# A change to a kernel

A Trainium2 kernel in raw Bass. Each change is traced through the code before it is run; then its result is given, and at the end why.

## The inputs

From the reference program:

~~~python
D_MODEL = 1024
BATCH = 1
SEQ = 1024
DEPTH = 1
DEC_BATCH = 8
DEC_SEQ = 1
PAST_LEN = 8192
PAGE_SIZE = 128
MIX_WIDTH = D_MODEL
A_WIDTH = 3 * MIX_WIDTH // 8
A_HEADS = 4
A_HEAD_DIM = A_WIDTH // A_HEADS
CHUNK = 128
B_WIDTH = 3 * MIX_WIDTH // 8
B_BLOCKS = 8
B_BLOCK_DIM = B_WIDTH // B_BLOCKS
CONV_WIDTH = 4
LRU_C = 8.0
C_WIDTH = MIX_WIDTH - A_WIDTH - B_WIDTH
C_HEADS = 4
C_HEAD_DIM = C_WIDTH // C_HEADS
N_MEM = 256
IN_WIDTH = 3 * A_WIDTH + 2 * B_WIDTH + 2 * C_WIDTH
EPS = 1e-6
kernel_name = "hymba_gmlp_rglru_memxattn_step"
_drawn_inputs = setup_inputs
def setup_inputs(seed: int = 0) -> dict:
    key = jax.random.key(seed)
    ks = jax.random.split(key, 32)
    f32 = jnp.float32
    nrm = lambda k, s, sc: jax.random.normal(k, s, f32) * sc
    a_init = jax.random.uniform(ks[20], (DEPTH, B_WIDTH), f32, 0.9, 0.999)
    return {
        "x_prompt": nrm(ks[0], (BATCH, SEQ, D_MODEL), 1.0),
        "x_sample": nrm(ks[1], (DEC_BATCH, DEC_SEQ, D_MODEL), 1.0),
        "mem_prompt": nrm(ks[2], (BATCH, N_MEM, D_MODEL), 1.0),
        "cache_mem_k": nrm(ks[3], (DEPTH, DEC_BATCH, N_MEM, C_HEADS, C_HEAD_DIM), 1.0),
        "cache_mem_v": nrm(ks[4], (DEPTH, DEC_BATCH, N_MEM, C_HEADS, C_HEAD_DIM), 1.0),
        "state_conv": nrm(ks[5], (DEPTH, DEC_BATCH, CONV_WIDTH - 1, B_WIDTH), 1.0),
        "state_h": nrm(ks[6], (DEPTH, DEC_BATCH, B_WIDTH), 0.5),
        "g_pre": 1.0 + nrm(ks[7], (DEPTH, D_MODEL), 0.02),
        "g_post": 1.0 + nrm(ks[8], (DEPTH, D_MODEL), 0.02),
        "w_in": nrm(ks[9], (DEPTH, D_MODEL, IN_WIDTH), D_MODEL ** -0.5),
        "w_out": nrm(ks[10], (DEPTH, MIX_WIDTH, D_MODEL), MIX_WIDTH ** -0.5),
        "g_v": 1.0 + nrm(ks[11], (DEPTH, A_WIDTH), 0.02),
        "w_s": nrm(ks[12], (DEPTH, A_HEADS, CHUNK, CHUNK), CHUNK ** -0.5),
        "b_s": 1.0 + nrm(ks[13], (DEPTH, A_HEADS, CHUNK), 0.02),
        "w_conv": nrm(ks[14], (DEPTH, CONV_WIDTH, B_WIDTH), CONV_WIDTH ** -0.5),
        "b_conv": nrm(ks[15], (DEPTH, B_WIDTH), 0.01),
        "w_a": nrm(ks[16], (DEPTH, B_BLOCKS, B_BLOCK_DIM, B_BLOCK_DIM), B_BLOCK_DIM ** -0.5),
        "b_a": nrm(ks[17], (DEPTH, B_WIDTH), 0.01),
        "w_x": nrm(ks[18], (DEPTH, B_BLOCKS, B_BLOCK_DIM, B_BLOCK_DIM), B_BLOCK_DIM ** -0.5),
        "b_x": nrm(ks[19], (DEPTH, B_WIDTH), 0.01),
        "lru_lambda": jnp.log(a_init) - jnp.log1p(-a_init),
        "g_mem": 1.0 + nrm(ks[21], (DEPTH, D_MODEL), 0.02),
        "w_mk": nrm(ks[22], (DEPTH, D_MODEL, C_WIDTH), D_MODEL ** -0.5),
        "w_mv": nrm(ks[23], (DEPTH, D_MODEL, C_WIDTH), D_MODEL ** -0.5),
    }
def setup_inputs(seed=0):
    import zlib
    import numpy as np
    out = dict(_drawn_inputs(seed))
    spreads = {}
    factors = {'g_post': 38.735,
     'g_v': 25.641,
     'b_s': 45.084,
     'b_a': 22.797,
     'b_x': 8.0,
     'g_mem': 20.508,
     'cache_mem_k': 3.904,
     'cache_mem_v': 3.118}
    for name, (base, spread) in spreads.items():
        noise = np.random.default_rng([zlib.crc32(name.encode()), seed]).standard_normal(out[name].shape)
        drawn = base * np.exp(spread * noise) if base else spread * noise
        out[name] = __import__('jax').numpy.asarray(drawn.astype(out[name].dtype))
    for name, factor in factors.items():
        out[name] = (out[name] * factor).astype(out[name].dtype)
    return out
~~~

## The kernel

This version passes the check below. Parts that the changes do not touch are left out, as marked.

~~~python
from contextlib import ExitStack
import numpy as np
import concourse.bass as bass
from concourse import mybir
F = mybir.dt.float32
R = mybir.dt.float32r
ALU = mybir.AluOpType
ACT = mybir.ActivationFunctionType
AX = mybir.AxisListType
P = 128
DM = 1024
NT, NS = 1024, 8
TT = NT + NS
KT = DM // P
NG = 3
GN = TT // NG
NCH = NT // P
LASTC = TT - P
EPS = 1e-6
NM, MT = 256, 2
NH, HD = 4, 64
AH, AD = 4, 96
AW = AH * AD
LRU_C = 8.0
T_Q, T_GC, T_XB, T_V, T_GA, T_GB, T_U, N_TILES = 0, 2, 4, 7, 10, 13, 16, 19
ATT0 = 4
PAR = {}
_at = 0
for _name, _n in (("g_pre", 8), ("g_mem", 8), ("w_conv", 12), ("b_conv", 3), ("b_a", 3), ("b_x", 3),
                  ("lam", 3), ("st_conv", 72), ("st_h", 24), ("b_s", 4)):
    PAR[_name] = _at
# ... lines 32 to 37 stand in the diff
        self.eng, self.sem, self.base, self.k = eng, sem, 0, 0
    def mark(self, ins):
        ins.then_inc(self.sem, 1)
        self.k += 1
    def wait(self):
        self.eng.wait_ge(self.sem, self.base + self.k)
    def link(self, ins):
        self.mark(ins)
        self.wait()
def build(nc, d):
    with ExitStack() as ctx:
        def sb(name, shape, dt=F):
            return ctx.enter_context(nc.sbuf_tensor(name, shape, dt))
        def sem(name):
            return ctx.enter_context(nc.semaphore(name))
# ... lines 53 to 70 stand in the diff
        ssv, rstdv = sb("ssv", [P, 36]), sb("rstdv", [P, 36])
        mx, negm = sb("mx", [P, 4]), sb("negm", [P, 4])
        sums, rsum = sb("sums", [P, 4]), sb("rsum", [P, 4])
        nba, nsp, lt = sb("nba", [P, 3]), sb("nsp", [P, 3]), sb("lt", [P, 6, 3])
        qb = sb("qb", [P, 2, NS, NH])
        sy, ry = sb("sy", [P, 4]), sb("ry", [P, 2])
# ... lines 77 to 97 stand in the diff
            if n in (0, 1, 7):
                return w_stage[:, n % 7, :], 16
            return (wo_early[:, n - 2, :] if n < 6 else zT[:, 0, 0:DM]), 16
        def pc(name, i=0, n=1):
            return par[:, PAR[name] + i:PAR[name] + i + n]
        par_in, rows_in, gatew_in, wsT_in, memn_in = map(sem, (
            "par_in", "rows_in", "gatew_in", "wsT_in", "memn_in"))
        memT_in = [sem(f"memT_in{i}") for i in range(4)]
        wm_in = [sem(f"wm_in{i}") for i in range(4)]
        xT_in = [sem(f"xT_in{k}") for k in range(KT)]
        w_in = [sem(f"w_in{i}") for i in range(2)]
        x_in = [sem(f"x_in{i}") for i in range(2)]
        c_in = [sem(f"cache_in{i}") for i in range(6)]
        wo_in = [sem(f"wo_in{i}") for i in range(KT)]
        gpost_in = sem("gpost_in")
        y_stored = [sem(f"y_stored{i}") for i in range(2)]
        kv_stored, conv_stored, h_stored, vs_stored = map(sem, (
            "kv_stored", "conv_stored", "h_stored", "vs_stored"))
        const_set, w_masked, wlo_done, qc_done, xsq_done, whi_done, xhi_done = map(sem, (
# ... lines 117 to 127 stand in the diff
        ixc_done, gbm_done = sem("ixc_done"), sem("gbm_done")
        q_done = sem("q_done")
        y_half, ysq_half, y_last = map(sem, ("y_half", "ysq_half", "y_last"))
        vsq_done, vsum_done, vroot_done, vms_done, vr_done, vn_done = map(sem, (
            "vsq_done", "vsum_done", "vroot_done", "vms_done", "vr_done", "vn_done"))
        gasig_done, ga_done, gar_done = map(sem, ("gasig_done", "ga_done", "gar_done"))
        sp_done, mix_done, mT_done, a_done = map(sem, ("sp_done", "mix_done", "mT_done", "a_done"))
        decay_done, rest_done, root_b_done, scan_done, placed = map(sem, (
            "decay_done", "rest_done", "root_b_done", "scan_done", "placed"))
        gbsig_done, b_done = map(sem, ("gbsig_done", "b_done"))
        qb_done, s1c_done, s2_done, snegm_done, sp_exp, sp_norm, s3_done, s3c_done, cs_done = map(sem, (
# ... lines 139 to 147 left out
        def _(sp):
            def load_w(m, slot):
                sp.dma_start(w_stage[:, slot, :], d["w_tiles"][m]).then_inc(w_in[slot], 16)
            def load_cache(n):
                if n >= 6:
                    sp.wait_ge(cache_read, n - 5)
                src = d["kcT"][n] if n < NS else d["vc"][n - NS]
# ... lines 155 to 161 left out
            for i in range(4):
                kk = slice(2 * i, 2 * i + 2)
# ... lines 164 to 244 left out
            for n in range(2):
                half = slice(n * 512, (n + 1) * 512)
# ... lines 247 to 255 left out
        def _(pe):
# ... lines 257 to 262 left out
            def gemm(m, g, slot):
                if g == 0:
                    pe.wait_ge(wlo_done, m + 1)
                pe.wait_ge(z_used, m * 3 + (g - 2))
                for k in range(KT):
                    last = parts(g, slot, k, slice(g * GN, (g + 1) * GN))
                last.then_inc(z_done, 1)
            pe.wait_ge(wlo_done, 1)
            for k in range(KT):
                pe.wait_ge(xlo_done, k + 1)
                for g in range(NG):
                    last = parts(g, 0, k, slice(g * GN, (g + 1) * GN))
                    if k == KT - 1:
                        last.then_inc(z_done, 1)
# ... lines 277 to 290 stand in the diff
                src = probs[:, c * P:(c + 1) * P] if c < NCH else probsT[:, 0:P]
# ... lines 292 to 298 stand in the diff
                for mt in range(MT):
# ... lines 300 to 317 stand in the diff
                    for b in range(2):
                        pe.wait_ge(p_done, s * 4 + (2 + 2 * b))
                        for n in range(4):
                            last = pe.transpose(ps[:, 5 + b, n * P:(n + 1) * P],
# ... lines 322 to 340 stand in the diff
                for gate in range(2):
                    n = (j * 3 + g) * 2 + gate
                    if n >= 3:
                        pe.wait_ge(gate_used, n - 2)
# ... lines 345 to 347 left out
                    cols, bank = slice(g * GN, (g + 1) * GN), 3 + n % 3
# ... lines 349 to 351 left out
                    for x, kin in pairs:
                        if kin != j:
                            r, c = (slice(96, 128), slice(0, 32)) if kin < j else (slice(0, 32), slice(96, 128))
                            last = pe.matmul(ps[c, bank, 0:GN], gate_w[r, gate, x, c], mixT[r, 3 + kin, cols],
                                             start=False, stop=True, skip_group_check=True)
                    last.then_inc(gate_done, 1)
            def col0(c):
                return min(c * P, LASTC)
# ... lines 360 to 378 stand in the diff
                    for t in range(2):
                        last = pe.matmul(ps[:, 5, mt * 32 + n * NH:mt * 32 + (n + 1) * NH],
                                         cache_ring[:, n % 6, t * NM + mt * P:t * NM + (mt + 1) * P],
                                         qb[:, t, n, :], start=(t == 0), stop=(t == 1))
                last.then_inc(cache_read, 1)
            def sample_values(n):
                part = NS + n
                pe.wait_ge(c_in[part % 6], 16 * (part // 6 + 1))
                for t in range(2):
                    at = (t * NS + n) * NH
# ... lines 389 to 393 left out
            pe.wait_ge(qb_done, 4)
            for g in range(NG):
                gemm(13, g, 1)
# ... lines 397 to 402 stand in the diff
                if g == 0:
                    pe.wait_ge(s1c_done, 1)
                    for mt in range(MT):
# ... lines 406 to 420 stand in the diff
                    pe.wait_ge(sp_norm, 1)
                    pe.wait_ge(gate_used, 12)
                    for mt in range(MT):
                        last = pe.matmul(ps[:, 5, mt * 32:(mt + 1) * 32], p_s[:, mt * P:(mt + 1) * P],
                                         ident[0:32, 0:32], start=True, stop=True)
# ... lines 426 to 435 stand in the diff
            for g in range(NG):
                gemm(16, g, 0)
                gates(2, g)
            pe.wait_ge(a_done, 9)
# ... lines 440 to 449 left out
                        last = product(u, k, n, x)
                last.then_inc(y_done, 1)
# ... lines 452 to 463 stand in the diff
                    pe.wait_ge(y_used, i * 2 + (v + 1))
                    project(i * 2 + (v + 2), 1 - v)
# ... lines 466 to 472 left out
        def _(act):
            own = Tally(act, act_own)
            def split_w(m, slot, arrived):
                act.wait_ge(w_in[slot], arrived)
                if not isinstance(m, int) or m >= 2:
                    act.wait_ge(z_done, m * 3 + (-3))
                act.activation(w_hi[:, slot, :], w_stage[:, slot, :], ACT.Copy).then_inc(whi_done, 1)
            def split_tile(m):
                split_w(m, m % 2, 16 * (m // 2 + 1))
            act.wait_ge(lam_done, 1)
            act.activation(lt[:, 1, :], lt[:, 0, :], ACT.Exp, scale=-1.0).then_inc(elam_done, 1)
            split_tile(0)
            act.wait_ge(par_in, 16)
            for k in range(KT):
                if k == 6:
# ... lines 488 to 493 stand in the diff
            for c in range(9):
                act.wait_ge(x_in[c % 2], 16 * (c // 2 + 1))
                if c:
                    act.wait_ge(xsq_done, c)
                act.activation(probsT[:, 0:DM], x_ring[:, c % 2, 0:DM], ACT.Square,
                               accum_out=ssq[:, c:c + 1]).then_inc(xsq_done, 1)
# ... lines 500 to 504 left out
            act.wait_ge(kvp_done, 1)
            act.wait_ge(rep_done, 1)
            for mt in range(MT):
                act.activation(kv[:, mt, :], ps[:, 3 + mt, :], ACT.Copy, scale=rstd[:, 9 + mt:10 + mt]).then_inc(kv_done, 1)
# ... lines 509 to 535 stand in the diff
                    act.wait_ge(gate_done, n + 1)
                    act.activation(dst[:, g * GN:(g + 1) * GN], ps[:, 3 + n % 3, 0:GN], ACT.Sigmoid,
                                   bias=pc(bias, j)).then_inc(gate_used, 1)
            def decay(j):
                act.wait_ge(gate_used, 6 * (j + 1))
                act.wait_ge(placed, 2 * j)
                act.activation(s_th, s_r, ACT.Tanh, scale=nsp[:, j:j + 1]).then_inc(decay_done, 1)
                act.activation(s_a2, s_r, ACT.Exp, scale=lt[:, 5, j:j + 1]).then_inc(decay_done, 1)
                act.wait_ge(decay_done, 3 * j + 2)
                act.activation(s_r, s_r, ACT.Exp, scale=nsp[:, j:j + 1]).then_inc(decay_done, 1)
            def place(j):
# ... lines 547 to 549 left out
                act.activation(mixT[:, 3 + j, :], s_th, ACT.Copy).then_inc(placed, 1)
                act.activation(h_last[:, j, :], s_th[:, NT - 1:TT], ACT.Copy).then_inc(placed, 1)
            def root_b(j):
# ... lines 553 to 559 stand in the diff
            act.wait_ge(pTp_done, 16)
            act.wait_ge(qb_done, 4)
            act.wait_ge(conv_done, 3)
            act.wait_ge(conv_stored, 48)
            for g in range(NG):
                gate_sigmoids(0, g)
                for c in range(3 * g, 3 * g + 3):
                    act.wait_ge(vt_done, c + 1)
# ... lines 568 to 589 left out
            act.activation(p_s, ps[0:32, 5, 0:NM], ACT.Exp, bias=sst[:, 1:2], scale=HD ** -0.5,
                           accum_out=sst[:, 2:3]).then_inc(sp_exp, 1)
            gate_sigmoids(1, 1)
            gate_sigmoids(1, 2)
            place(0)
            split_tile(16)
# ... lines 596 to 602 stand in the diff
                act.wait_ge(gbm_done, g)
                act.activation(s_sig, zT[:, 8 + g, :], ACT.Sigmoid).then_inc(gbsig_done, 1)
# ... lines 605 to 611 left out
            def split_o(c0, slot):
                act.activation(o_hi[:, slot, :].rearrange("p (k n) -> p k n", k=KT),
                               mixT[:, :, bass.ds(c0, P)], ACT.Copy).then_inc(ohi_done, 1)
            def y_stats(c, u):
# ... lines 616 to 622 stand in the diff
            act.wait_ge(z_done, 3 * (N_TILES - 1))
            act.wait_ge(c_done, NCH)
            act.wait_ge(b_done, 3)
            act.wait_ge(z_used, 3 * (N_TILES - 1) + 1)
            split_o(0, 1)
            act.wait_ge(z_done, 3 * N_TILES)
            for n, k in enumerate(K_ORDER):
                act.wait_ge(wo_in[n], 16)
                act.activation(wo_hi[:, k, 0:DM], wo_source(n)[0], ACT.Copy).then_inc(wohi_done, 1)
# ... lines 632 to 641 left out
            act.wait_ge(y_done, 7)
            split_o(LASTC, 1)
# ... lines 644 to 650 stand in the diff
        @block.gpsimd
        def _(pool):
            own = Tally(pool, pool_own)
            def low_w(m, slot):
                pool.wait_ge(whi_done, m + 1)
                pool.tensor_tensor(w_lo[:, slot, :], w_stage[:, slot, :], w_hi[:, slot, :].bitcast(F),
                                   ALU.subtract).then_inc(wlo_done, 1)
            own.link(pool.memset(ident[:, :], 0.0))
            pool.affine_select(out=ident[:, :], in_=ident[:, :], compare_op=ALU.not_equal, fill=1.0, base=0,
                               pattern=[[-1, P]], channel_multiplier=1).then_inc(const_set, 1)
# ... lines 661 to 666 stand in the diff
            pool.affine_select(out=wsT[:, :, :], in_=wsT[:, :, :], compare_op=ALU.is_ge, fill=0.0, base=0,
                               pattern=[[0, AH], [1, P]], channel_multiplier=-1).then_inc(w_masked, 1)
            low_w(4, 0)
            pool.wait_ge(q_done, 3)
# ... lines 671 to 677 stand in the diff
                pool.tensor_tensor(s_i, s_i, mixT[:, 3 + j, :], ALU.mult).then_inc(ixc_done, 1)
            low_w(13, 1)
# ... lines 680 to 682 left out
            for q, (c0, n) in enumerate(((0, 4), (4, 4), (8, 1))):
                pool.wait_ge(vr_done, q + 1)
                pool.tensor_tensor(v_tok[:, c0:c0 + n, :], v_tok[:, c0:c0 + n, :],
                                   rows[:, 0:AW].unsqueeze(1).broadcast_to([P, n, AW]), ALU.mult).then_inc(vn_done, 1)
# ... lines 687 to 718 left out
        def _(dve):
# ... lines 720 to 734 left out
            for k in range(KT):
                dve.wait_ge(xhi_done, k + 1)
                dve.scalar_tensor_tensor(x_lo[:, k, :], mixT[:, k, :], pc("g_pre", k), x_hi[:, k, :].bitcast(F),
                                         ALU.mult, ALU.subtract).then_inc(xlo_done, 1)
            for g in range(NG):
                raw(0, g, zT[:, 0, grp(g)])
            for i in range(4):
                kk = slice(2 * i, 2 * i + 2)
# ... lines 743 to 748 stand in the diff
            own.link(dve.tensor_scalar(lt[:, 3, :], lt[:, 1, :], 2.0, None, ALU.add))
            own.link(dve.reciprocal(lt[:, 4, :], lt[:, 3, :]))
            own.link(dve.tensor_tensor(lt[:, 3, :], lt[:, 4, :], lt[:, 1, :], ALU.mult))
# ... lines 752 to 761 left out
            dve.tensor_scalar(ssq[:, :], ssq[:, :], 1.0 / DM, EPS, ALU.mult, ALU.add).then_inc(ms_done, 1)
            dve.wait_ge(root_done, 1)
            own.link(dve.reciprocal(rstd[:, :], rstd[:, :]))
            dve.tensor_copy(probs[:, 0:NT].rearrange("p (c n) -> p c n", c=NCH),
                            rstd[:, 0:NCH].unsqueeze(2).broadcast_to([P, NCH, P])).then_inc(rep_done, 1)
            dve.tensor_copy(probsT[:, 0:P], rstd[:, 8:9].broadcast_to([P, P])).then_inc(rep_done, 1)
            for g in range(NG):
# ... lines 769 to 778 stand in the diff
                for hh in range(2):
                    r = slice(hh * HD, (hh + 1) * HD)
                    dve.tensor_copy(qb[r, t, :, 2 * t + hh], zT[r, t, NT:TT]).then_inc(qb_done, 1)
            for j, sig in enumerate((probs, probsT)):
                dve.wait_ge(gcsig_done, j + 1)
                dve.tensor_tensor(mixT[:, 6 + j, :], mixT[:, 6 + j, :], sig[:, :], ALU.mult).then_inc(gc_done, 1)
            dve.wait_ge(gc_done, 2)
            def attend(m, s, c0, dst, between=(None,) * 3):
                for hh in range(2):
                    dve.wait_ge(sc_done, s * 2 + (hh + 1))
                    own.mark(dve.tensor_reduce(mx[:, 2 * hh:2 * hh + 2],
                                               ps[:, 3 + hh, :].rearrange("p (t n) -> p t n", t=2), AX.X, ALU.max))
                own.wait()
                dve.tensor_scalar(negm[:, :], mx[:, :], -HD ** -0.5, None, ALU.mult).then_inc(negm_done, 1)
# ... lines 793 to 815 stand in the diff
                def tap(back):
                    w = pc("w_conv", 4 * j + 3 - back)
# ... lines 818 to 821 left out
                def first():
                    dve.wait_ge(z_used, 3 * (T_XB + j + 1))
# ... lines 824 to 828 left out
                def third():
                    own.wait()
# ... lines 831 to 837 stand in the diff
                attend(i + ATT0, i, i * P,
                       lambda g: zf[:, bass.ds(i * TT + (2 * TT + g * GN), GN)])
                assert own.k == per
# ... lines 841 to 883 left out
            for g in range(NG):
# ... lines 885 to 893 left out
                for c in range(3 * g, 3 * g + 3):
# ... lines 895 to 899 left out
                    else:
# ... lines 901 to 903 left out
                        dve.tensor_tensor(vc, vc, rows[:, AW + 4:AW + 8].unsqueeze(2).broadcast_to([P, AH, AD]),
                                          ALU.add).then_inc(mix_done, 1)
            dve.wait_ge(gar_done, 3)
            for g in range(NG):
                evac(15, g, zT[:, 10, grp(g)])
                for c in range(3 * g, 3 * g + 3):
# ... lines 910 to 916 stand in the diff
            def times_u(m, g):
                out = mixT[:, m - T_U, grp(g)]
                dve.wait_ge(z_done, 3 * m + g + 1)
                dve.tensor_tensor(out, ps[:, g, 0:GN], out, ALU.mult).then_inc(z_used, 1)
            dve.wait_ge(a_done, 9)
# ... lines 922 to 945 left out
            for n, k in enumerate(K_ORDER):
                dve.wait_ge(wohi_done, n + 1)
                dve.tensor_tensor(wo_lo[:, k, 0:DM], wo_source(n)[0], wo_hi[:, k, 0:DM].bitcast(F),
                                  ALU.subtract).then_inc(wo_done, 1)
            dve.wait_ge(gpost_in, 16)
            def finish(c, u, stored):
                dve.wait_ge(ysq_done, c + 1)
                dve.tensor_scalar(sy[:, u:u + 1], sy[:, u:u + 1], 1.0 / DM, EPS, ALU.mult, ALU.add).then_inc(yms_done, 1)
                dve.wait_ge(yroot_done, c + 1)
# ... lines 955 to 961 stand in the diff
                finish(c, 1 - c, 0)
            base = own.base + own.k
            with dve.Fori(0, 3) as i:
# ... lines 965 to 970 left out
            dve.tensor_scalar(sy[:, 1:2], sy[:, 1:2], 1.0 / DM, EPS, ALU.mult, ALU.add).then_inc(yms_done, 1)
            dve.wait_ge(yroot_done, 9)
            own.link(dve.reciprocal(ry[:, 1:2], ry[:, 1:2]))
            dve.wait_ge(y_stored[1], 16 * 4)
# ... lines 975 to 981 stand in the diff
         "o_h": [P, 3, 1 + NS], "o_vs": [NS, AW]}
def kernel(**inputs):
# ... lines 984 to 994 left out
    cols = np.concatenate([w_in[:, cuts[n]:cuts[n] + P * t] for n, t in order], axis=1)
# ... lines 996 to 1011 left out
        "memT": tiles(a["mem_prompt"][0].T),
        "w_mem": tiles(np.concatenate([a["w_mk"][0], a["w_mv"][0]], axis=1)),
# ... lines 1014 to 1031 left out
    for name, shape in _OUTS.items():
# ... lines 1033 to 1038 left out
    hh = r["o_h"].transpose(1, 0, 2).reshape(AW, 1 + NS)
# ... lines 1040 to 1044 left out
~~~

## The check

Each version is built for the chip and then run in the instruction-level simulator with its race detector on. The run must end, and the outputs must be finite and agree with the reference within bounds. A version can fail by a data race, a semaphore race, a deadlock, NaN or inf, wrong values, a read of memory that it has not written, or a refusal by the build. The simulator fills memory that was never written with NaN and refuses most reads of bytes that still belong to an earlier tile.

## Change 1, to the kernel above

~~~diff
--- before.py
+++ after.py
@@ -32,6 +32,7 @@
     _at += _n
 N_PAR = _at
 K_ORDER = [3, 4, 5, 6, 7, 0, 1, 2]
+MIX_BANKS = (6, 7, 4)
 GATE_PAIRS = [(0, 0), (1, 0), (0, 1), (1, 1), (2, 1), (1, 2), (2, 2)]
 class Tally:
     def __init__(self, eng, sem):
@@ -53,18 +54,14 @@
         x_hi, x_lo = sb("x_hi", [P, KT, TT], R), sb("x_lo", [P, KT, TT], R)
         w_stage = sb("w_stage", [P, 2, DM])
         w_hi, w_lo = sb("w_hi", [P, 2, DM], R), sb("w_lo", [P, 2, DM], R)
-        mixT = sb("mixT", [P, KT, TT])
-        zT = sb("zT", [P, 11, TT])
         rstdB = sb("rstdB", [P, TT])
-        probs, probsT = sb("probs", [P, TT]), sb("probsT", [P, TT])
+        probs = sb("probs", [P, TT])
         kv = sb("kv", [P, MT, 512])
-        kT = sb("kT", [P, 2, NM])
-        x_ring = sb("x_ring", [P, 2, TT])
+        small_T = sb("small_T", [P, 2, 64])
         rows = sb("rows", [P, AW + 8])
         gate_w = sb("gate_w", [P, 2, len(GATE_PAIRS), P])
         wsT = sb("wsT", [P, AH, P])
         ident = sb("ident", [P, P])
-        q_chunk = sb("q_chunk", [P, 2, 2, P])
         attn = sb("attn", [P, NM])
         par = sb("par", [P, N_PAR])
         ssq, rstd = sb("ssq", [P, 11]), sb("rstd", [P, 11])
@@ -77,21 +74,47 @@
         sst = sb("sst", [32, 4])
         h_last = sb("h_last", [P, 3, NS + 1])
         ps = ctx.enter_context(nc.psum_tensor("ps", [P, 8, 512], F))
+        with nc.sbuf_tensor("mixT", [P, KT, TT], F) as mixT, \
+             nc.sbuf_tensor("zT", [P, 11, TT], F) as zT, \
+             nc.sbuf_tensor("x_ring", [P, 2, TT], F) as x_ring, \
+             nc.sbuf_tensor("probsT", [P, TT], F) as probsT:
+            pass
+        MIX0, Z0 = 0, KT * TT
+        XR0 = Z0 + 11 * TT
+        PT0 = XR0 + 2 * TT
+        filled = 0
+        def over(name, at, shape):
+            nonlocal filled
+            if at > filled:
+                sb(f"gap_{name}", [P, at - filled])
+            filled = at + int(np.prod(shape[1:]))
+            return sb(name, shape, R)
+        memT_hi = over("memT_hi", MIX0, [P, KT, NM])
+        w_mem_hi = over("w_mem_hi", MIX0 + 2 * TT, [P, KT, 512])
+        memT_lo = over("memT_lo", Z0 + 2 * TT, [P, KT, NM])
+        w_mem_lo = over("w_mem_lo", Z0 + 4 * TT, [P, KT, 512])
+        k_hh = over("k_hh", Z0 + 8 * TT, [P, 2, 2, NM])
+        q_st = over("q_st", Z0 + 8 * TT + 1024, [P, 2, 2, 2, P])
+        probsT_lo = over("probsT_lo", Z0 + 8 * TT + 2048, [P, 1024])
+        v_hl = over("v_hl", XR0, [P, MT, NH, 2 * HD])
+        k_lo = over("k_lo", XR0 + 1024, [P, 2, NM])
+        probsT_hi = over("probsT_hi", PT0, [P, 1024])
         zf = zT[:, :, :].rearrange("p a b -> p (a b)")
         memT = zf[:, 2 * TT:2 * TT + KT * NM].rearrange("p (k m) -> p k m", k=KT)
         w_mem = zf[:, 4 * TT:4 * TT + KT * 512].rearrange("p (k m) -> p k m", k=KT)
         mem_nat = zf[:, 8 * TT:8 * TT + MT * DM].rearrange("p (k m) -> p k m", k=MT)
+        xf = x_ring[:, :, :].rearrange("p a b -> p (a b)")
         v_tok = zf[:, TT:TT + 9 * AW].rearrange("p (c n) -> p c n", c=9)
-        v_sq = x_ring[:, :, :].rearrange("p a b -> p (a b)")[:, 0:4 * AW].rearrange("p (c n) -> p c n", c=4)
+        v_sq = xf[:, 0:4 * AW].rearrange("p (c n) -> p c n", c=4)
         cache_ring = zf[:, 5 * TT:5 * TT + 6 * 512].rearrange("p (c n) -> p c n", c=6)
         wo_early = zf[:, TT:TT + 4 * DM].rearrange("p (c n) -> p c n", c=4)
         y_out = zf[:, 5 * TT:5 * TT + 2 * DM].rearrange("p (c n) -> p c n", c=2)
         g_post = zf[:, 7 * TT:7 * TT + DM]
         s_r, s_i, s_th = zT[:, 0, :], probs[:, :], probsT[:, :]
         s_a2, s_sig = x_ring[:, 0, :], x_ring[:, 1, :]
-        sT_s = kT[:, 0, 0:64]
+        sT_s = small_T[:, 0, :]
         p_s = kv[0:32, 0, 0:NM]
-        pT_s = kT[:, 1, 0:64].rearrange("p (m n) -> p m n", m=2)
+        pT_s = small_T[:, 1, :].rearrange("p (m n) -> p m n", m=2)
         o_hi, o_lo = w_hi, w_lo
         wo_hi, wo_lo = x_hi, x_lo
         def wo_source(n):
@@ -117,11 +140,14 @@
             "const_set", "w_masked", "wlo_done", "qc_done", "xsq_done", "whi_done", "xhi_done"))
         xlo_done, memg_done, ms_done, root_done, rep_done, rstdB_done = map(sem, (
             "xlo_done", "memg_done", "ms_done", "root_done", "rep_done", "rstdB_done"))
-        kvp_done, kv_done, kTp_done, kT_done = map(sem, ("kvp_done", "kv_done", "kTp_done", "kT_done"))
+        kvp_done, kv_done, kTp_done, khi_done, klo_done, vhi_done, vlo_done = map(sem, (
+            "kvp_done", "kv_done", "kTp_done", "khi_done", "klo_done", "vhi_done", "vlo_done"))
+        mhi_done, mlo_done, wmhi_done, wmlo_done = map(sem, ("mhi_done", "mlo_done", "wmhi_done", "wmlo_done"))
+        qhi_done = sem("qhi_done")
         z_done, z_used, rstdp_done = map(sem, ("z_done", "z_used", "rstdp_done"))
         gcsig_done, gc_done = map(sem, ("gcsig_done", "gc_done"))
-        sc_done, negm_done, p_done, pTp_done, pTa_done, pTb_done = map(sem, (
-            "sc_done", "negm_done", "p_done", "pTp_done", "pTa_done", "pTb_done"))
+        sc_done, negm_done, p_done, pTp_done, pThi_done, pTlo_done = map(sem, (
+            "sc_done", "negm_done", "p_done", "pTp_done", "pThi_done", "pTlo_done"))
         pv_done, attn_done, attnT_done, c_done = map(sem, ("pv_done", "attn_done", "attnT_done", "c_done"))
         lam_done, elam_done, nsp_done, conv_done = map(sem, ("lam_done", "elam_done", "nsp_done", "conv_done"))
         gate_done, gate_used, vt_done, vt_used = map(sem, ("gate_done", "gate_used", "vt_done", "vt_used"))
@@ -277,14 +303,17 @@
             for g in range(NG):
                 gemm(1, g, 1)
             for k in range(KT):
-                pe.wait_ge(memg_done, k // 2 + 1)
-                pe.wait_ge(wm_in[k // 2], 16)
+                pe.wait_ge(mlo_done, k // 2 + 1)
+                pe.wait_ge(wmlo_done, k // 2 + 1)
                 for mt in range(MT):
-                    last = pe.matmul(ps[:, 3 + mt, :], memT[:, k, mt * P:(mt + 1) * P], w_mem[:, k, :],
-                                     start=(k == 0), stop=(k == KT - 1))
+                    for n, (a, w) in enumerate(((memT_hi, w_mem_hi), (memT_lo, w_mem_hi),
+                                                (memT_hi, w_mem_lo))):
+                        last = pe.matmul(ps[:, 3 + mt, :], a[:, k, mt * P:(mt + 1) * P], w[:, k, :],
+                                         start=(k == 0 and n == 0), stop=(k == KT - 1 and n == 2))
             last.then_inc(kvp_done, 1)
             for g in range(NG):
                 gemm(2, g, 0)
+            gemm(3, 0, 1)
             pe.wait_ge(rep_done, 2)
             pe.wait_ge(const_set, 1)
             for c in range(9):
@@ -292,7 +321,7 @@
                 last = pe.transpose(ps[:, 5 + c // 4, (c % 4) * P:(c % 4 + 1) * P], src, ident[:, :])
                 if c >= 7:
                     last.then_inc(rstdp_done, 1)
-            gemm(3, 0, 1)
+            gemm(3, 1, 1)
             pe.wait_ge(kv_done, 2)
             pe.wait_ge(rstdB_done, 3)
             for t in range(2):
@@ -300,18 +329,20 @@
                     last = pe.transpose(ps[:, 5, t * NM + mt * P:t * NM + (mt + 1) * P],
                                         kv[:, mt, t * P:(t + 1) * P], ident[:, :])
             last.then_inc(kTp_done, 1)
-            gemm(3, 1, 1)
             gemm(3, 2, 1)
-            pe.wait_ge(kT_done, 1)
+            pe.wait_ge(khi_done, 4)
+            pe.wait_ge(klo_done, 2)
             with pe.Fori(0, 4) as i:
                 for u in range(2):
                     m, s = i * 2 + (ATT0 + u), i * 2 + u
-                    pe.wait_ge(qc_done, s + 1)
+                    pe.wait_ge(qc_done, s * 2 + 2)
                     for t in range(2):
                         for hh in range(2):
                             rows_h = slice(hh * HD, (hh + 1) * HD)
-                            last = pe.matmul(ps[:, 3 + hh, t * NM:(t + 1) * NM], q_chunk[rows_h, u, t, :],
-                                             kT[rows_h, t, :], start=True, stop=True)
+                            out = ps[:, 3 + hh, t * NM:(t + 1) * NM]
+                            pe.matmul(out, q_st[:, u, hh, t, :], k_hh[:, hh, t, :], start=True, stop=False)
+                            last = pe.matmul(out, q_st[rows_h, u, hh, t, :], k_lo[rows_h, t, :],
+                                             start=False, stop=True)
                             if t == 1:
                                 last.then_inc(sc_done, 1)
                     gemm(m, 0, u)
@@ -322,19 +353,22 @@
                                                 probs[:, (4 * b + n) * P:(4 * b + n + 1) * P], ident[:, :])
                         last.then_inc(pTp_done, 1)
                     gemm(m, 1, u)
-                    pe.wait_ge(pTa_done, s + 1)
-                    pe.wait_ge(pTb_done, s + 1)
+                    pe.wait_ge(vlo_done, 1)
                     for h in range(NH):
+                        if h % 2 == 0:
+                            pe.wait_ge(pTlo_done, s * 2 + (h // 2 + 1))
                         for mt in range(MT):
-                            n = 2 * h + mt
-                            last = pe.matmul(ps[:, 7, h * HD:(h + 1) * HD], probsT[:, n * P:(n + 1) * P],
-                                             kv[:, mt, 256 + h * HD:256 + (h + 1) * HD],
-                                             start=(mt == 0), stop=(mt == 1))
+                            pT = slice((2 * h + mt) * P, (2 * h + mt + 1) * P)
+                            pe.matmul(ps[:, 7, h * 2 * HD:(h + 1) * 2 * HD], probsT_hi[:, pT], v_hl[:, mt, h, :],
+                                      start=(mt == 0), stop=(mt == 1), skip_group_check=True)
+                            last = pe.matmul(ps[:, 7, h * 2 * HD:h * 2 * HD + HD], probsT_lo[:, pT],
+                                             v_hl[:, mt, h, 0:HD], start=False, stop=True,
+                                             skip_group_check=True)
                     last.then_inc(pv_done, 1)
                     gemm(m, 2, u)
                     pe.wait_ge(attn_done, s + 1)
                     for t in range(2):
-                        last = pe.transpose(ps[:, 7, 256 + t * P:256 + (t + 1) * P],
+                        last = pe.transpose(ps[:, 7, t * P:(t + 1) * P],
                                             attn[:, t * P:(t + 1) * P], ident[:, :])
                     last.then_inc(attnT_done, 1)
             def gates(j, g):
@@ -360,19 +394,22 @@
             pe.wait_ge(conv_done, 3)
             pe.wait_ge(gatew_in, 16)
             pe.wait_ge(p_done, 32)
-            pe.wait_ge(pTa_done, 8)
-            pe.wait_ge(pTb_done, 8)
-            pe.wait_ge(c_done, 8)
+            pe.wait_ge(pTlo_done, 16)
+            def v_transpose(c):
+                if c == 1:
+                    pe.wait_ge(c_done, 8)
+                if c >= 2:
+                    pe.wait_ge(vt_used, c - 1)
+                for j in range(3):
+                    last = pe.transpose(ps[:, 6 + c % 2, j * P:(j + 1) * P],
+                                        zT[:, 5 + j, col0(c):col0(c) + P], ident[:, :])
+                last.then_inc(vt_done, 1)
             for g in range(NG):
                 gemm(12, g, 0)
+                v_transpose(3 * g)
+                v_transpose(3 * g + 1)
                 gates(0, g)
-                for c in range(3 * g, 3 * g + 3):
-                    if c >= 2:
-                        pe.wait_ge(vt_used, c - 1)
-                    for j in range(3):
-                        last = pe.transpose(ps[:, 6 + c % 2, j * P:(j + 1) * P],
-                                            zT[:, 5 + j, col0(c):col0(c) + P], ident[:, :])
-                    last.then_inc(vt_done, 1)
+                v_transpose(3 * g + 2)
             def sample_scores(n):
                 pe.wait_ge(c_in[n % 6], 16 * (n // 6 + 1))
                 for mt in range(MT):
@@ -397,6 +434,13 @@
                 pe.wait_ge(gate_used, 6)
                 for n in range(3 * g, min(3 * g + 3, NS)):
                     sample_scores(n)
+            def spatial(c):
+                pe.wait_ge(vn_done, c // 4 + 1)
+                pe.wait_ge(vt_used if c < 2 else mix_done, 9 if c < 2 else c - 1)
+                for h in range(AH):
+                    last = pe.matmul(ps[:, 6 + c % 2, h * AD:(h + 1) * AD], wsT[:, h, :],
+                                     v_tok[:, c, h * AD:(h + 1) * AD], start=True, stop=True)
+                last.then_inc(sp_done, 1)
             pe.wait_ge(w_masked, 1)
             for g in range(NG):
                 gemm(14, g, 0)
@@ -406,15 +450,11 @@
                         last = pe.matmul(ps[0:32, 5, mt * P:(mt + 1) * P], sT_s[:, mt * 32:(mt + 1) * 32],
                                          ident[:, :], start=True, stop=True)
                     last.then_inc(s2_done, 1)
+                spatial(3 * g)
+                spatial(3 * g + 1)
                 gates(1, g)
-                for c in range(3 * g, 3 * g + 3):
-                    if c < NCH:
-                        pe.wait_ge(vn_done, c // 4 + 1)
-                        pe.wait_ge(vt_used if c < 2 else mix_done, 9 if c < 2 else c - 1)
-                        for h in range(AH):
-                            last = pe.matmul(ps[:, 6 + c % 2, h * AD:(h + 1) * AD], wsT[:, h, :],
-                                             v_tok[:, c, h * AD:(h + 1) * AD], start=True, stop=True)
-                        last.then_inc(sp_done, 1)
+                if g < 2:
+                    spatial(3 * g + 2)
             for g in range(NG):
                 gemm(15, g, 1)
                 if g == 1:
@@ -426,10 +466,12 @@
                     last.then_inc(s3_done, 1)
                 for c in range(3 * g, 3 * g + 3):
                     pe.wait_ge(mix_done, 9)
-                    if c >= 2:
-                        pe.wait_ge(a_done, c - 1)
+                    if c >= 3:
+                        pe.wait_ge(a_done, c - 2)
+                    elif c == 2:
+                        pe.wait_ge(gate_used, 12)
                     for j in range(3):
-                        last = pe.transpose(ps[:, 6 + c % 2, j * P:(j + 1) * P],
+                        last = pe.transpose(ps[:, MIX_BANKS[c % 3], j * P:(j + 1) * P],
                                             v_tok[:, c, j * P:(j + 1) * P], ident[:, :])
                     last.then_inc(mT_done, 1)
             pe.wait_ge(s3c_done, 1)
@@ -452,12 +494,12 @@
             def product(u, k, n, x):
                 ok, cols = slice(k * P, (k + 1) * P), slice(n * 512, (n + 1) * 512)
                 for part, (o, w) in enumerate(((o_hi, wo_hi), (o_hi, wo_lo), (o_lo, wo_hi))):
-                    last = pe.matmul(ps[:, 2 * u + n, :], o[:, u, ok], w[:, k, cols],
+                    last = pe.matmul(ps[:, 3 * u + n, :], o[:, u, ok], w[:, k, cols],
                                      start=(x == 0 and part == 0), stop=(x == KT - 1 and part == 2))
                 return last
-            pe.wait_ge(z_used, 3 * N_TILES)
             pe.wait_ge(gate_used, 18)
             project(0, 1, first=True)
+            pe.wait_ge(z_used, 3 * N_TILES)
             project(1, 0)
             with pe.Fori(0, 3) as i:
                 for v in range(2):
@@ -488,6 +530,13 @@
                     split_tile(1)
                 act.wait_ge(xT_in[k], 16)
                 act.activation(x_hi[:, k, :], mixT[:, k, :], ACT.Copy, scale=pc("g_pre", k)).then_inc(xhi_done, 1)
+            act.wait_ge(xlo_done, KT)
+            for i in range(4):
+                kk = slice(2 * i, 2 * i + 2)
+                act.wait_ge(memg_done, i + 1)
+                act.activation(memT_hi[:, kk, :], memT[:, kk, :], ACT.Copy).then_inc(mhi_done, 1)
+                act.wait_ge(wm_in[i], 16)
+                act.activation(w_mem_hi[:, kk, :], w_mem[:, kk, :], ACT.Copy).then_inc(wmhi_done, 1)
             act.wait_ge(memn_in, 16)
             for mt in range(MT):
                 own.link(act.activation(probsT[:, 0:DM], mem_nat[:, mt, :], ACT.Square, accum_out=ssq[:, 9 + mt:10 + mt]))
@@ -509,27 +558,49 @@
             for b, (a, n) in enumerate(((0, 512), (0, 512), (P - NS, NS))):
                 act.wait_ge(rstdp_done, 1 + b // 2)
                 act.activation(rstdB[:, b * 512:b * 512 + n], ps[:, 5 + b, a:a + n], ACT.Copy).then_inc(rstdB_done, 1)
+            act.wait_ge(kv_done, 2)
+            act.activation(v_hl[:, :, :, 0:HD], kv[:, :, 256:512].rearrange("p m (h n) -> p m h n", h=NH),
+                           ACT.Copy).then_inc(vhi_done, 1)
+            def split_q(c0, slot):
+                for hh in range(2):
+                    r = slice(hh * HD, (hh + 1) * HD)
+                    act.activation(q_st[r, slot, hh, :, :], zT[r, 0:2, bass.ds(c0, P)], ACT.Copy).then_inc(qhi_done, 1)
             act.wait_ge(kTp_done, 1)
-            act.activation(kT[:, :, :].rearrange("p a b -> p (a b)"), ps[:, 5, :], ACT.Copy).then_inc(kT_done, 1)
+            for src in range(2):
+                for hh in range(2):
+                    r, to = slice(hh * HD, (hh + 1) * HD), (hh + src) % 2
+                    act.activation(k_hh[to * HD:(to + 1) * HD, hh, :, :],
+                                   ps[r, 5, :].rearrange("p (t n) -> p t n", t=2), ACT.Copy).then_inc(khi_done, 1)
+            act.wait_ge(q_done, 2)
+            split_q(0, 0)
             split_tile(4)
             for j, sig in enumerate((probs, probsT)):
                 act.wait_ge(q_done, 3)
                 act.wait_ge(z_used, 3 * (T_GC + j + 1))
                 act.activation(sig[:, :], mixT[:, 6 + j, :], ACT.Sigmoid).then_inc(gcsig_done, 1)
             act.wait_ge(gc_done, 2)
-            with act.Fori(0, 4) as i:
-                for u in range(2):
-                    m, s = i * 2 + (ATT0 + u), i * 2 + u
-                    split_w(m + 1, 1 - u, i * 16 + 16 * (3 + u))
-                    act.wait_ge(negm_done, s + 1)
-                    for h in range(NH):
-                        t, hh = h // 2, h % 2
-                        n = hh * 2 + t
-                        act.activation(probs[:, h * NM:(h + 1) * NM], ps[:, 3 + hh, t * NM:(t + 1) * NM],
-                                       ACT.Exp, bias=negm[:, n:n + 1], scale=HD ** -0.5,
-                                       accum_out=sums[:, h:h + 1]).then_inc(p_done, 1)
-                    act.wait_ge(pTp_done, s * 2 + 1)
-                    act.activation(probsT[:, 0:512], ps[:, 5, :], ACT.Copy).then_inc(pTa_done, 1)
+            def attention(s):
+                act.wait_ge(negm_done, s + 1)
+                for h in range(NH):
+                    t, hh = h // 2, h % 2
+                    n = hh * 2 + t
+                    act.activation(probs[:, h * NM:(h + 1) * NM], ps[:, 3 + hh, t * NM:(t + 1) * NM],
+                                   ACT.Exp, bias=negm[:, n:n + 1], scale=HD ** -0.5,
+                                   accum_out=sums[:, h:h + 1]).then_inc(p_done, 1)
+                for b in range(2):
+                    act.wait_ge(pTp_done, s * 2 + (b + 1))
+                    act.activation(probsT_hi[:, b * 512:(b + 1) * 512], ps[:, 5 + b, :],
+                                   ACT.Copy).then_inc(pThi_done, 1)
+            split_tile(ATT0 + 1)
+            attention(0)
+            with act.Fori(0, 3) as i:
+                for v in range(2):
+                    split_q(i * (2 * P) + (v + 1) * P, 1 - v)
+                    split_w(i * 2 + (ATT0 + 2 + v), v, i * 16 + 64)
+                    attention(i * 2 + (v + 1))
+            split_q(7 * P, 1)
+            split_tile(12)
+            attention(7)
             def gate_sigmoids(j, g):
                 for gate, (dst, bias) in enumerate(((s_r, "b_a"), (s_i, "b_x"))):
                     n = (j * 3 + g) * 2 + gate
@@ -553,7 +624,7 @@
                 act.wait_ge(rest_done, j + 1)
                 act.activation(s_th, s_th, ACT.Sqrt, scale=-1.0).then_inc(root_b_done, 1)
             split_tile(13)
-            act.wait_ge(qc_done, NCH)
+            act.wait_ge(pv_done, NCH)
             for j in range(2):
                 act.wait_ge(z_used, 3 * (T_GA + j + 1))
                 act.activation(zT[:, 9 + j, :], mixT[:, j, :], ACT.Sigmoid).then_inc(gasig_done, 1)
@@ -596,7 +667,7 @@
             decay(1)
             root_b(1)
             act.wait_ge(s3_done, 1)
-            act.activation(kT[:, 1, 0:64], ps[:, 5, 0:64], ACT.Copy).then_inc(s3c_done, 1)
+            act.activation(small_T[:, 1, :], ps[:, 5, 0:64], ACT.Copy).then_inc(s3c_done, 1)
             split_tile(17)
             for g in range(NG):
                 act.wait_ge(z_used, 3 * (T_GB + g + 1))
@@ -616,7 +687,7 @@
                 act.wait_ge(y_done, c + 1)
                 if not isinstance(c, int) or c > 0:
                     act.wait_ge(ysq_done, c)
-                act.activation(probs[:, 0:DM].rearrange("p (a b) -> p a b", a=2), ps[:, 2 * u:2 * u + 2, :],
+                act.activation(probs[:, 0:DM].rearrange("p (a b) -> p a b", a=2), ps[:, 3 * u:3 * u + 2, :],
                                ACT.Square, accum_out=sy[:, u:u + 1]).then_inc(ysq_done, 1)
                 act.wait_ge(yms_done, c + 1)
                 act.activation(ry[:, u:u + 1], sy[:, u:u + 1], ACT.Sqrt).then_inc(yroot_done, 1)
@@ -644,7 +715,7 @@
             y_stats(7, 0)
             for n in range(2):
                 act.wait_ge(y_half, n + 1)
-                act.activation(probs[:, n * 512:(n + 1) * 512], ps[:, 2 + n, :], ACT.Square,
+                act.activation(probs[:, n * 512:(n + 1) * 512], ps[:, 3 + n, :], ACT.Square,
                                accum_out=sy[:, 2 + n:3 + n]).then_inc(ysq_half, 1)
             act.wait_ge(yms_done, 9)
             act.activation(ry[:, 1:2], sy[:, 1:2], ACT.Sqrt).then_inc(yroot_done, 1)
@@ -661,6 +732,11 @@
             pool.memset(qb[:, :, :, :], 0.0).then_inc(const_set, 1)
             pool.wait_ge(wlo_done, 1)
             low_w(1, 1)
+            for i in range(4):
+                kk = slice(2 * i, 2 * i + 2)
+                pool.wait_ge(wmhi_done, i + 1)
+                pool.tensor_tensor(w_mem_lo[:, kk, :], w_mem[:, kk, :], w_mem_hi[:, kk, :].bitcast(F),
+                                   ALU.subtract).then_inc(wmlo_done, 1)
             low_w(2, 0)
             low_w(3, 1)
             pool.wait_ge(wsT_in, 16)
@@ -671,7 +747,11 @@
             with pool.Fori(0, 4) as i:
                 for u in range(2):
                     m, s = i * 2 + (ATT0 + u), i * 2 + u
-                    pool.tensor_copy(q_chunk[:, u, :, :], zT[:, 0:2, bass.ds(i * (2 * P) + u * P, P)]).then_inc(qc_done, 1)
+                    pool.wait_ge(qhi_done, s * 2 + 2)
+                    for hh in range(2):
+                        r, to = slice(hh * HD, (hh + 1) * HD), slice((1 - hh) * HD, (2 - hh) * HD)
+                        pool.tensor_tensor(q_st[to, u, hh, :, :], zT[r, 0:2, bass.ds(i * (2 * P) + u * P, P)],
+                                           q_st[r, u, hh, :, :].bitcast(F), ALU.subtract).then_inc(qc_done, 1)
                     low_w(m + 1, 1 - u)
             def keep_xc(j):
                 pool.wait_ge(gate_used, 6 * (j + 1))
@@ -743,6 +823,9 @@
                 dve.wait_ge(memT_in[i], 16)
                 dve.tensor_tensor(memT[:, kk, :], memT[:, kk, :],
                                   pc("g_mem", 2 * i, 2).unsqueeze(2).broadcast_to([P, 2, NM]), ALU.mult).then_inc(memg_done, 1)
+                dve.wait_ge(mhi_done, i + 1)
+                dve.tensor_tensor(memT_lo[:, kk, :], memT[:, kk, :], memT_hi[:, kk, :].bitcast(F),
+                                  ALU.subtract).then_inc(mlo_done, 1)
             for g in range(NG):
                 raw(1, g, zT[:, 1, grp(g)])
             dve.wait_ge(elam_done, 1)
@@ -769,10 +852,19 @@
                 raw(2, g, mixT[:, 6, grp(g)])
             dve.wait_ge(rstdB_done, 3)
             dve.wait_ge(z_used, 9)
-            for tile in (mixT[:, 6, :], zT[:, 0, :], zT[:, 1, :]):
+            for tile in (zT[:, 0, :], zT[:, 1, :]):
                 dve.tensor_tensor(tile, tile, rstdB[:, :], ALU.mult).then_inc(q_done, 1)
+            dve.wait_ge(vhi_done, 1)
+            dve.tensor_tensor(v_hl[:, :, :, HD:2 * HD], kv[:, :, 256:512].rearrange("p m (h n) -> p m h n", h=NH),
+                              v_hl[:, :, :, 0:HD].bitcast(F), ALU.subtract).then_inc(vlo_done, 1)
+            for hh in range(2):
+                r = slice(hh * HD, (hh + 1) * HD)
+                dve.wait_ge(khi_done, hh + 1)
+                dve.tensor_tensor(k_lo[r, :, :], ps[r, 5, :].rearrange("p (t n) -> p t n", t=2),
+                                  k_hh[r, hh, :, :].bitcast(F), ALU.subtract).then_inc(klo_done, 1)
             for g in range(NG):
                 evac(3, g, mixT[:, 7, grp(g)])
+            dve.tensor_tensor(mixT[:, 6, :], mixT[:, 6, :], rstdB[:, :], ALU.mult).then_inc(q_done, 1)
             dve.wait_ge(const_set, 2)
             dve.wait_ge(q_done, 3)
             for t in range(2):
@@ -793,23 +885,28 @@
                 if between[0]:
                     between[0]()
                 evac(m, 0, dst(0))
-                dve.wait_ge(pTp_done, s * 2 + 2)
-                dve.tensor_copy(probsT[:, 512:1024], ps[:, 6, :]).then_inc(pTb_done, 1)
+                for b in range(2):
+                    half = slice(b * 512, (b + 1) * 512)
+                    dve.wait_ge(pThi_done, s * 2 + (b + 1))
+                    dve.tensor_tensor(probsT_lo[:, half], ps[:, 5 + b, :], probsT_hi[:, half].bitcast(F),
+                                      ALU.subtract).then_inc(pTlo_done, 1)
                 dve.wait_ge(p_done, s * 4 + 4)
                 own.link(dve.reciprocal(rsum[:, :], sums[:, :]))
                 if between[1]:
                     between[1]()
                 evac(m, 1, dst(1))
                 dve.wait_ge(pv_done, s + 1)
-                dve.tensor_tensor(attn[:, :].rearrange("p (h n) -> p h n", h=NH),
-                                  ps[:, 7, 0:256].rearrange("p (h n) -> p h n", h=NH),
-                                  rsum[:, :].unsqueeze(2).broadcast_to([P, NH, HD]), ALU.mult).then_inc(attn_done, 1)
+                by_head = attn[:, :].rearrange("p (h n) -> p h n", h=NH)
+                both = ps[:, 7, :].rearrange("p (h n) -> p h n", h=NH)
+                own.link(dve.tensor_copy(by_head, both[:, :, HD:2 * HD]))
+                own.link(dve.tensor_tensor(by_head, both[:, :, 0:HD], by_head, ALU.add))
+                dve.tensor_tensor(by_head, by_head, rsum[:, :].unsqueeze(2).broadcast_to([P, NH, HD]), ALU.mult).then_inc(attn_done, 1)
                 if between[2]:
                     between[2]()
                 evac(m, 2, dst(2))
                 dve.wait_ge(attnT_done, s + 1)
                 cols = mixT[:, 6:8, bass.ds(c0, P)]
-                dve.tensor_tensor(cols, ps[:, 7, 256:512].rearrange("p (t n) -> p t n", t=2), cols,
+                dve.tensor_tensor(cols, ps[:, 7, 0:256].rearrange("p (t n) -> p t n", t=2), cols,
                                   ALU.mult).then_inc(c_done, 1)
             def convolve(j):
                 xb, xc = zT[:, 2 + j, :], mixT[:, 3 + j, :]
@@ -831,7 +928,7 @@
                     tap(3).then_inc(conv_done, 1)
                 return first, second, third
             base = own.k
-            per = 3
+            per = 5
             own.base, own.k = base, 0
             with dve.Fori(0, 3) as i:
                 own.base, own.k = i * per + base, 0
@@ -910,7 +1007,7 @@
                     dve.wait_ge(mT_done, c + 1)
                     n, a = (P, 0) if c < NCH else (NS, P - NS)
                     dve.tensor_tensor(mixT[:, 0:3, c * P:c * P + n],
-                                      ps[:, 6 + c % 2, 0:AW].rearrange("p (j n) -> p j n", j=3)[:, :, a:a + n],
+                                      ps[:, MIX_BANKS[c % 3], 0:AW].rearrange("p (j n) -> p j n", j=3)[:, :, a:a + n],
                                       mixT[:, 0:3, c * P:c * P + n], ALU.mult).then_inc(a_done, 1)
             rest(1)
             scan(1)
@@ -955,7 +1052,7 @@
                 own.link(dve.reciprocal(ry[:, u:u + 1], ry[:, u:u + 1]))
                 if not isinstance(stored, int) or stored:
                     dve.wait_ge(y_stored[u], stored)
-                dve.scalar_tensor_tensor(y_out[:, u, :].rearrange("p (a b) -> p a b", a=2), ps[:, 2 * u:2 * u + 2, :],
+                dve.scalar_tensor_tensor(y_out[:, u, :].rearrange("p (a b) -> p a b", a=2), ps[:, 3 * u:3 * u + 2, :],
                                          ry[:, u:u + 1], g_post.rearrange("p (a b) -> p a b", a=2),
                                          ALU.mult, ALU.mult).then_inc(y_used, 1)
             for c in range(2):
@@ -975,7 +1072,7 @@
             dve.wait_ge(x_in[1], 16 * 9)
             for n in range(2):
                 half = slice(n * 512, (n + 1) * 512)
-                own.link(dve.scalar_tensor_tensor(y_out[:, 1, half], ps[:, 2 + n, :], ry[:, 1:2], g_post[:, half],
+                own.link(dve.scalar_tensor_tensor(y_out[:, 1, half], ps[:, 3 + n, :], ry[:, 1:2], g_post[:, half],
                                                   ALU.mult, ALU.mult))
                 dve.tensor_tensor(y_out[:, 1, half], y_out[:, 1, half], x_ring[:, 1, half], ALU.add).then_inc(y_last, 1)
 _OUTS = {"o_y": [TT, DM], "o_kv": [P, MT, 512], "o_conv": [P, 3, 3 + NS], "o_st": [P, 72],
~~~

### Trace

1. Hunks in order.
- `MIX_BANKS = (6, 7, 4)`.
- `mixT`, `zT`, `x_ring`, `probsT` move into a closed `with` block. Ten float32r tensors are allocated over them by `over`. `kT` and `q_chunk` go, and `small_T` comes.
- New semaphores: `khi_done`, `klo_done`, `vhi_done`, `vlo_done`, `mhi_done`, `mlo_done`, `wmhi_done`, `wmlo_done`, `qhi_done`, `pThi_done`, `pTlo_done`.
- PE: hi/lo kv product (banks 3, 4); gemm(3) reordered; stacked scores; PV in all of bank 7; attention transposes at bank 7, columns 0:256; `v_transpose` and `spatial` reordered; `MIX_BANKS`; output banks `3 * u + n`; the `z_used` wait moved.
- ACT: memory splits, `v_hl`, `k_hh`, `split_q`, peeled attention loop, `pv_done` wait, new banks.
- Pool: `w_mem_lo`, low half of `q_st`.
- DVE: `memT_lo`, `v_hl` low, `k_lo`, new `q_done` order, `probsT_lo`, summed `attn`, `per = 5`, new banks.

2. Layout, in elements, TT = 1032. Z0 = 8256, XR0 = 19608, PT0 = 21672.
- `memT_hi` [0, 2048) lies on mixT rows 0-1, and `w_mem_hi` [2064, 6160) on rows 2-5. Row 6 starts at 6192.
- `memT_lo` lies exactly on `memT`, `w_mem_lo` exactly on `w_mem`.
- `k_hh`, `q_st`, `probsT_lo` cover zT offsets 8256 to 11328 of 11352, on `mem_nat` and zT rows 8-10.
- `v_hl` and `k_lo` cover `x_ring` 0 to 1536. `probsT_hi` covers `probsT`.
- No `at` falls below `filled`. The allocator's placement and padding are not printed, so the offsets are taken as written. The overlay adds no space.

3. Are old readers finished before the overlays are written? `act.wait_ge(xlo_done, KT)` precedes the `memT_hi` writes, and DVE's `x_lo` reads of mixT raise that count. The in-place `memT_lo` and `w_mem_lo` wait on `mhi_done` and `wmhi_done`. `k_hh` follows the `own.link` Squares of `mem_nat`. `v_hl` follows `kv_done` 2, which follows `rep_done`, downstream of `ms_done`. DVE's waits before `ms_done` and the SP block (kv store, later `x_ring` loads) are left out.

4. Stale reads by name. `sig[:, :]` and the conv tiles are written under the old names before they are read. `col0` caps at LASTC, and zT rows 5-7 hold tiles 7-9 of `dst` (rows 2+i). Every new R tensor is fully written: `k_hh` by four copies (both halves, both hh), `q_st` half by ACT and half by Pool, `v_hl` 0:HD by ACT and HD:2HD by DVE.

5. Does the attention loop's `dst` collide with the overlay? The printed loop writes `zf` at `i*TT + 2*TT`, rows 2-4 for i = 0..2. If the pattern continues, tiles 7, 8, 9 land in rows 5, 6, 7, and tiles 10, 11 (T_GA) are read by ACT from `mixT[:, j, :]`, j = 0, 1. Rows 8-10 stay free, and `zT[:, 9 + j]` is now written after `pv_done` 8, which follows the last reads of `q_st` and `probsT_lo`. No collision on the printed lines.

6. Early order. PE: gemm(3,0) waits `z_used` ≥ 7, raised by raw(2,0), which DVE issues after `rep_done`. gemm(3,1) needs 8, raw(2,1). The kT transposes need `kv_done` 2 and `rstdB_done` 3, both independent of later DVE work. gemm(3,2) needs 9. DVE's `khi_done` wait needs `kTp_done`, available before evac(3). ACT `q_done` 2 now means zT rows 0 and 1, which is what `split_q` reads. No cycle. In bank 5, DVE's hh=0 read (partitions 0-63) waits `khi_done` 1, while ACT's third copy (src=1, hh=0) reads `ps[0:64, 5]` too. These are two unordered reads of the same bank and quadrants. The Trainium skill, "PSUM — Partial Sum Buffer", counts read against read by two engines as a collision. The sequence: copy 1 completes, DVE starts, ACT runs copy 2 (partitions 64-127), then copy 3 (0-63), with no wait on `klo_done`. For hh=1, DVE waits `khi_done` 2 and copy 4 reads 64-127 again. This is a real unguarded bank conflict. Whether the detector reports read pairs is not stated.

7. Pool operand legality. `pool.tensor_tensor(q_st[to, ...], zT[r, ...], q_st[r, ...])`: both inputs start at the same partition, and the output starts 64 partitions away. The Trainium skill, "GPSIMD Engine Reference", says each core works on its own 16 partitions for ordinary elementwise work; it does not say how a shifted output is treated. This is a possible refusal.

8. `split_q` slot reuse. Trip i=0, v=0 writes slot 1 (chunk 1), fresh. v=1 writes slot 0 (chunk 2) after `attention(1)`, whose `negm_done` 2 follows `sc_done` 4. The scores of chunk 0 ended before that. Pool's read of slot 0 ended at `qc_done` 2, which PE awaited. The last `split_q(7P, 1)` follows `attention(6)`. Closed. `split_w` values: i=0 gives tile 6 slot 0 at 64 = 16·(3+1), tile 7 slot 1 at 64; i=2 gives tile 11 at 96. They match `split_tile`.

9. Attention banks. Scores of s+1 overwrite banks 3/4 after PE's `p_done` 4s+4 wait. Transposes of s+1 into banks 5/6 follow PE's `pTlo_done` 2s+2 wait. `probsT_hi` of s+1 is written after `pTp_done` of s+1, a PE increment behind the PV matmuls; the Trainium skill, "TensorE: Matmul & The Clock Gate", states that matmuls finish in program order. Bank 7: PV of s+1 waits `pTlo_done` 2s+3, raised by a DVE instruction issued after the `c_done` read of s, with `own.wait()` between them. The same chain already stood through `pTb_done`, and it holds by those intervening links. `per`: 2 marks + 1 link was 3; that count with two new links gives 5.

10. PV accumulation, head h: mt=0 starts over 128 columns, the low product adds on 64, mt=1 adds both. The next head's start clears bits only after the earlier group is complete. Sum of halves gives hi·hi + hi·lo + lo·hi. Values are right.

11. Later banks. `v_transpose(0)` uses bank 6 after `pTlo_done` 16; c=1 uses bank 7 after `c_done` 8. Can `v_transpose(3)`, `(4)` before gates(0,1) block? They need `vt_used` 2 and 3. ACT's order is sigmoids(0,0), chunks 0-2, sigmoids(0,1), chunks 3, 4, so `vt_used` 3 (chunk 2) comes before gates(0,1). For g=0, gates(0,0) follows transposes 0 and 1, which need no `vt_used`. No cycle. `spatial(7)` needs `mix_done` 6, from DVE group 1; DVE's waits there are left out. Bank 4 for c=2 waits `gate_used` 12; gates(2,·) follow `a_done` waits only up to 6 (c=8), while gates(2,0) n=13 writes bank 4. Chunk 8 sits in bank 4, read by DVE at `a_done` 9. gemm(16,0) waits `z_used` 46, gemm(15) evacs being 46-48, so only evac(15,0). The printed `pe.wait_ge(a_done, 9)` comes after the loop.

12. Correction check on step 11. Lines 433-435 hold `pe.wait_ge(s3c_done, 1)` and end there, before `for g`. So gates(2,0): n=12 → bank 3, n=13 → bank 4, waiting only `gate_used` 11 and left-out lines 345-347. DVE has a `wait_ge(a_done, 9)` before `times_u`, but that gates `z_used` 49, first needed by gemm(17,0), or none in gemm(16,g) (46, 47, 48). gemm(16,0) needs only 46. Nothing printed orders the n=13 write of bank 4 after DVE's read of chunk 8, which waits `mT_done` 9, raised just before. `s3c_done` comes from ACT, waiting `s3_done` at g=1. Lines 345-347 could wait on `conv_done`, which was long met.

13. Output banks: `project(0, 1)` uses banks 3, 4 after `gate_used` 18; banks 0, 1 follow `z_used` 57. Consistent.

14. Weighing. The unordered write of bank 4 by gates(2,0) against DVE's read of chunk 8 is a write-read race on the printed lines, unless lines 345-347 close it. The bank 5 read pair of step 6 comes earlier and is also of that class. A refusal of the shifted Pool output is possible and would come first, but it is unsupported. The forecast is a data race.

Verdict before the run: it fails with a data race (chance of passing: 30 in 100).

### Result

The version failed with a data race.

~~~text
PsumBankConflict: PSUM bank conflict (core 0): DVE READ(ps) and the earlier Activation READ(ps) both use PSUM bank 5, partitions 0-31, and nothing orders them: the earlier instruction is Activation instruction #42 and engine DVE is only synchronized with Activation instructions through #40.
Prior Instruction I-2121 : ACT Activation out=[dt.float32r@k_hh_set+65536:[[1024, 64], [1, 512]]] in=[dt.float32@ps_set+2560:[[4096, 64], [1, 512]], 0, 1, 0] func=ActivationFunctionType.Copy  update:S[khi_done]++1
Current Instruction I-2784 : DVE TensorTensor wait:S[khi_done]>=1 out=[dt.float32r@k_lo_set:[[512, 64], [1, 512]]] in=[dt.float32@ps_set+2560:[[4096, 64], [1, 512]], dt.float32@k_hh_set:[[1024, 64], [1, 512]]] op=AluOpType.subtract  update:S[klo_done]++1
~~~

## Trying a fix

Step 6 found it: Activation #42 is copy 3 (`src` 1, `hh` 0), while `khi_done` 1 covers only #40; both read bank 5 (+2560), partitions 0-31. `k_lo` must wait for all four copies. Step 12's bank 4 write needs `a_done` 9 before `gates(2, 0)`.

~~~diff
--- before.py
+++ after.py
@@ -476,8 +476,8 @@
                     last.then_inc(mT_done, 1)
             pe.wait_ge(s3c_done, 1)
+            pe.wait_ge(a_done, 9)
             for g in range(NG):
                 gemm(16, g, 0)
                 gates(2, g)
-            pe.wait_ge(a_done, 9)
             for g, samples in enumerate(((0, 1), (2,), (3, 4), (5,), (6,), (7,))):
                 gemm(17 + g // 3, g % 3, 1 - g // 3)
@@ -860,5 +860,5 @@
             for hh in range(2):
                 r = slice(hh * HD, (hh + 1) * HD)
-                dve.wait_ge(khi_done, hh + 1)
+                dve.wait_ge(khi_done, 4)
                 dve.tensor_tensor(k_lo[r, :, :], ps[r, 5, :].rearrange("p (t n) -> p t n", t=2),
                                   k_hh[r, hh, :, :].bitcast(F), ALU.subtract).then_inc(klo_done, 1)
~~~

Four counts put every ACT copy of bank 5 before either DVE read, and those copies need only `kTp_done`, so no cycle forms. The moved wait needs DVE work fed by gemm 15 and the transposes, all issued earlier, and puts the chunk 8 read before gate product 13. Semaphore counts and space are unchanged. The risk is a further fault hidden behind the first, in the overlays or the left-out loads. Chance of passing: 72 in 100.

The patched version failed with a data race.

~~~text
RaceCondition: Serialization hazard (Pool instruction with Q7 core 4 writing SBUF partitions 64-79 then Pool instruction with Q7 core 0 writing SBUF partitions 64-79): the earlier instruction is Pool instruction #17 and engine Pool is only synchronized with Pool instructions through #15 when the current instruction issues; two Q7 cores both reading, or both writing, the same 16 SBUF partitions at the same time can corrupt data and hang the Pool engine (seen on trn2 hardware). Make the Pool engine wait for the earlier instruction's completion before it issues the current one.
Earlier instruction:
I-2534 :  PL TensorTensor wait:S[whi_done]>=5 out=[dt.float32r@w_lo_set:[[2048, 128], [1, 1024]]] in=[dt.float32@w_stage_set:[[2048, 128], [1, 1024]], dt.float32@w_hi_set:[[2048, 128], [1, 1024]]] op=AluOpType.subtract  update:S[wlo_done]++1
Current instruction:
[cut]
~~~

### A second try, on top of the first

The bank fault is gone and a second one that it hid shows. The earlier instruction, Pool #17, is `low_w(4, 0)` (`whi_done` 5): all 128 partitions, core 4 on 64-79. The message is cut before the current instruction, likely the first `q_st` subtract: its output starts at partition 64, so core 0 writes 64-79. Only #15 was awaited. The change's shifted `pool.tensor_tensor(q_st[to, ...])` set it off. `low_w(m + 1, 1 - u)` after each pair meets the same slip from the other side. The two subtracts of a pair start at 0 and 64 crosswise and keep core and partitions matched. Hence two Pool waits per chunk: `wlo_done` m + 1 before the pair, `qc_done` 2s + 2 after it.

~~~diff
--- before.py
+++ after.py
@@ -749,8 +749,10 @@
                     m, s = i * 2 + (ATT0 + u), i * 2 + u
                     pool.wait_ge(qhi_done, s * 2 + 2)
+                    pool.wait_ge(wlo_done, m + 1)
                     for hh in range(2):
                         r, to = slice(hh * HD, (hh + 1) * HD), slice((1 - hh) * HD, (2 - hh) * HD)
                         pool.tensor_tensor(q_st[to, u, hh, :, :], zT[r, 0:2, bass.ds(i * (2 * P) + u * P, P)],
                                            q_st[r, u, hh, :, :].bitcast(F), ALU.subtract).then_inc(qc_done, 1)
+                    pool.wait_ge(qc_done, s * 2 + 2)
                     low_w(m + 1, 1 - u)
             def keep_xc(j):
~~~

Tile m is the last low part issued before chunk s, so `wlo_done` has m + 1 increments by then, starting with 5 at m = 4. `qc_done` has 2s + 2 after each pair. Both waits count only Pool's own earlier work and, in `wlo_done`, DVE's low part of tile 0, for which Pool has already waited (`wlo_done` 1), so no deadlock can come of them, and both change of core mappings are covered. Pool work after the loop follows a full-width instruction. A later race or a wrong value, still hidden, remains the risk. Chance of passing: 74 in 100.

The patched version passed the check.

The run confirms that `khi_done` 4 and the Pool waits together satisfy the check; the patched version was not run on a chip. They cure both reported faults, giving up some overlap of ACT with DVE and between Pool's cores. For the `hh` = 0 subtraction a wait for 3 would do, since copy 4 reads partitions 64-127 only. "Step 12's bank 4 write needs `a_done` 9" is false: `s3c_done`, through `root_b(1)` and `rest(1)`, already gives that order, assuming that `rest(1)`, whose body is left out, raises `rest_done`. The moved wait is redundant.

## Why change 1 failed

Two engines must not use one PSUM bank and quadrant at once, and two reads count, by the Trainium skill, "PSUM — Partial Sum Buffer". Before the change one ACT copy into `kT` was the only printed reader of the transposed keys. The `hh` = 1 subtraction had the same gap against the fourth copy. On a chip, by that page, overlapping readers raise `PSUM_COLLISION` and mostly get wrong data.

The second fault has its own rule. Its message is cut before the current instruction; that this is the first `q_st` subtract is inferred from core 0 writing partitions 64-79. The Trainium skill, "GPSIMD Engine Reference", says that a Q7 core starts the next Pool instruction as soon as its own share is done. In a Pool compute instruction the cores are counted from the start partition of each operand, so an operand at partition 64 gives core 0 the partitions that a full-width one gives core 4. Before the change `q_chunk` was copied at full width, so core and partitions matched from one Pool instruction to the next.

The trace in hindsight. Step 6 found the pair reported first, but step 14 leaned first on step 12's bank 4 race.

Step 12's "Nothing printed orders the n=13 write of bank 4 after DVE's read of chunk 8" is false. It saw that `s3c_done` comes from ACT but missed that ACT runs `root_b(1)` first, which waits `rest_done` 2. DVE calls `rest(1)` only after the loop that reads chunk 8, and PE waits `s3c_done` before `gates(2, 0)`. So the write comes after the read and needs nothing from lines 345-347, though the body of `rest` is left out. Step 14 and the first try repeated the slip. Both runs held its moved wait, so neither tests the bank 4 lines as the change left them. The `z_used` counts of steps 11 and 12 (46, 47, 48 and 49) are right.

The runs settle two doubts: the detector reports read pairs, and the build accepts step 7's shifted Pool output. Step 7 looked for a refusal and missed that the shift sets two cores on the same partitions as the neighbouring `low_w`. Steps 2, 3, 5 and 11 also rested on unprinted lines or placement.

To carry over. When a change adds a second engine that reads or writes a PSUM bank, list every access the first engine makes to that bank and quadrant, and check that each is ordered either before or after the new access, not only the one whose result is consumed. Two reads collide as well. When a Pool operand starts at another partition than those of the Pool instructions around it, recount which core serves which partitions, and wait where two cores could otherwise be on the same partitions at once.
